# A change to a kernel

A Trainium2 kernel in raw Bass. Each change is traced through the code before it is run; then its result is given, and at the end why.

## The inputs

From the reference program:

~~~python
D_MODEL = 1024
BATCH = 1
SEQ = 512
DEPTH = 1
N_MIXERS = 2
N_META = 16
FOX_HEADS = 16
FOX_HEAD_DIM = D_MODEL // FOX_HEADS
FOX_Q_BLOCK = 128
HGRN_EXPAND = 128
HGRN_HEADS = D_MODEL // HGRN_EXPAND
HGRN_DK = HGRN_EXPAND
HGRN_DV = D_MODEL // HGRN_HEADS
HGRN_CHUNK = 64
FFN_HIDDEN = -(-8 * D_MODEL // (3 * 256)) * 256
N_FOX = (DEPTH + N_MIXERS - 1) // N_MIXERS
N_HGRN = DEPTH // N_MIXERS
EPS = 1e-6
GLA_HEADS = 4
GLA_DK = D_MODEL // 2 // GLA_HEADS
GLA_DV = D_MODEL // GLA_HEADS
GLA_GATE_RANK = 16
GLA_GATE_TAU = 16.0
GLA_CHUNK = 64
GLA_IN = 2 * GLA_HEADS * GLA_DK + GLA_HEADS * GLA_DV + GLA_GATE_RANK + GLA_HEADS * GLA_DV
MLA_HEADS = 8
MLA_NOPE = 128
MLA_ROPE = 64
MLA_V = D_MODEL // MLA_HEADS
MLA_Q_LORA = D_MODEL // 4
MLA_KV_LORA = D_MODEL // 8
MLA_IN = MLA_Q_LORA + MLA_KV_LORA + MLA_ROPE
MLA_SCALE = (MLA_NOPE + MLA_ROPE) ** -0.5
ROPE_THETA = 10000.0
Q_BLOCK = 128
MOE_GROUPS = 8
MOE_PER_GROUP = 8
MOE_EXPERTS = MOE_GROUPS * MOE_PER_GROUP
def setup_inputs(seed=0):
    out = dict(first_inputs(seed))
    for name, value in second_inputs(seed + 1).items():
        if name != "x":
            out[name + "_2"] = value
    return out
def setup_inputs(seed=0):
    import zlib
    import numpy as np
    out = dict(_drawn_inputs(seed))
    spreads = {}
    factors = {'attn_norm': 3.454, 'fox_q_norm': 5.936, 'fox_k_norm': 4.235, 'ffn_norm': 4.125}
    for name, (base, spread) in spreads.items():
        noise = np.random.default_rng([zlib.crc32(name.encode()), seed]).standard_normal(out[name].shape)
        drawn = base * np.exp(spread * noise) if base else spread * noise
        out[name] = __import__('jax').numpy.asarray(drawn.astype(out[name].dtype))
    for name, factor in factors.items():
        out[name] = (out[name] * factor).astype(out[name].dtype)
    return out
~~~

## The kernel

This version passes the check below. Parts that the changes do not touch are left out, as marked.

~~~python
from contextlib import ExitStack
import concourse.bass as bass
from concourse import mybir
F32 = mybir.dt.float32
F32R = mybir.dt.float32r
I32 = mybir.dt.int32
U32 = mybir.dt.uint32
ALU = mybir.AluOpType
ACT = mybir.ActivationFunctionType
AX = mybir.AxisListType.X
P = 128
EPS = 1e-6
# ... lines 13 to 15 left out
C = 32
# ... lines 17 to 19 left out
class Count:
    def __init__(self, eng, sem):
        self.eng, self.sem, self.n = eng, sem, 0
    def inc(self, ins):
        self.n += 1
        return ins.then_inc(self.sem, 1)
    def wait(self):
        self.eng.wait_ge(self.sem, self.n)
    def link(self, ins):
        self.inc(ins)
        self.wait()
# ... lines 31 to 33 left out
def program(nc, x, meta_tokens, attn_norm, ffn_norm, final_norm, fox_w_in, fox_b_f, fox_q_norm, fox_k_norm,
            fox_w_out, ffn_w_in, ffn_w_out, attn_norm_2, ffn_norm_2, final_norm_2, gla_w_in, gla_w_gate,
            gla_b_gate, gla_out_norm, gla_w_o, moe_w_group, moe_w_expert, moe_w1, moe_w3, moe_w2, out):
    _, SEQ, D = x.shape
    META = meta_tokens.shape[0]
    T = SEQ // P
# ... lines 40 to 55 left out
    EXPERTS = moe_w_expert.shape[2]
# ... lines 57 to 64 left out
    with ExitStack() as ctx:
        def sb(name, cols, dt=F32):
            return ctx.enter_context(nc.sbuf_tensor(name, [P, cols], dt))
        def sem(name):
            return ctx.enter_context(nc.semaphore(name))
        ps = ctx.enter_context(nc.psum_tensor("ps", [P, 8 * 512], F32))
        def bank(b, n=1):
            return ps[:, b * 512:(b + n) * 512]
# ... lines 73 to 77 left out
        xres_t = sb("xres", T * D)
        hT_t, hTr = with_halves("hT", KD * SEQ, 0, KD * SEQ)
        xn_t = sb("xn", T * D)
# ... lines 81 to 83 left out
        gainrow = sb("gainrow", D)
# ... lines 85 to 93 left out
        rstd = sb("rstd", 8)
# ... lines 95 to 103 left out
        tri, strict, ones, amask, gmask = (small(P) for _ in range(5))
# ... lines 105 to 114 left out
        xres = xres_t[:, :].rearrange("p (t d) -> p t d", t=T)
        hT = wring[:, W_SLOTS * 4096:].rearrange("p (k s) -> p k s", k=KD)
        hTh = [hTr[:, k * SEQ:(k + 1) * SEQ] for k in range(KD)]
        xn = xn_t[:, :].rearrange("p (t d) -> p t d", t=T)
# ... lines 119 to 123 left out
        at = [0]
# ... lines 125 to 196 left out
        s_row2 = sem("later_gainrow_in")
        s_cst = sem("constants_made")
        s_pool = sem("pool_self")
        s_ms = sem("mean_square_ready")
        s_pw = sem("root_taken")
        s_dve = sem("dve_self")
# ... lines 203 to 261 left out
        s_rt = sem("gla_rows_turned")
        s_rtA = sem("gla_rows_high_half")
        s_rtD = sem("gla_rows_low_half")
        s_hnrow = sem("moe_input_ready")
# ... lines 266 to 272 stand in the diff
        s_xw = sem("router_maxima")
        s_pre = sem("prefix_ready")
        s_cntc = sem("counts_out")
        s_tabs = sem("extra_blocks_counted")
# ... lines 277 to 283 left out
        s_M = sem("places_ready")
# ... lines 285 to 311 left out
        WG = gla_w_in[0].rearrange("(k p) n -> p k n", p=P)
        WGO = gla_w_o[0].rearrange("(k p) n -> p k n", p=P)
        tiles, tile_names, tile_at, tile_ready, tile_release = [], [], {}, {}, {}
# ... lines 315 to 318 left out
        def add_tile(name, cols, parts, release=None, ends=None, hold=None):
            w = len(tiles)
            slot = w % W_SLOTS
            k = max(a + n for a, n, _, _ in parts)
# ... lines 323 to 387 left out
        for name, c0, n in (("a", 2 * QK + D, 1), ("q", 0, 1), ("k", QK, 1), ("v", 2 * QK, 2), ("r", 2 * QK + D + RANK, 2)):
            for j in range(n):
# ... lines 390 to 395 left out
                parts = [(0, KD, 0, WG[:, :, c0 + j * 512:c0 + j * 512 + cols])]
# ... lines 397 to 406 left out
        NR = GROUPS + EXPERTS
# ... lines 408 to 412 left out
        def chunk_views(c):
# ... lines 414 to 418 left out
            if k is None:
                n = src.shape[1] * src.shape[2]
                return (src,) + tuple(wsplit[:, o + i * 512:o + i * 512 + n].rearrange("p (k n) -> p k n", k=src.shape[1]) for i in range(2))
# ... lines 422 to 424 left out
        def high_half(act, c):
# ... lines 426 to 442 left out
            act.copy(hi, src).then_inc(s_hi, 1)
# ... lines 444 to 458 left out
            t = c // 2
            n = 2 if t < T - 1 else 1
            return t * 2 * GH + (h + 1) * n if n == 1 else t * 2 * GH + 2 * h + c % 2 + 1
        ROW_BANKS = [(6, 7), (6, 7), (1, 2), (6, 7)]
# ... lines 463 to 468 stand in the diff
            return row_part(hTr[:, :], t, i)
        def row_low(t, i):
            return row_part(bigr[:, 12288:12288 + KD * SEQ], t, i)
        def row_bank(t, i):
# ... lines 473 to 511 left out
        R = BUNCH * C
        assert R == P and EXPERTS % BUNCH == 0
# ... lines 514 to 516 left out
        mhT = [arena[:, 256 + i * 64:256 + i * 64 + KF * C] for i in range(2)]
        place = arena[:, 384:384 + R]
        val, gate2, gate_more, vrel, vover, gates = (arena[:, 512 + i * 2 * T:512 + (i + 1) * 2 * T] for i in range(6))
# ... lines 520 to 528 left out
        def gate_inputs(g):
            at = 512 if isinstance(g, int) and g == 0 else 512 + 2 * T
# ... lines 531 to 553 left out
        ohs = rpart(T * EXPERTS, T)
        em = rpart(T * EXPERTS, T)
        rtm = rpart(T * EXPERTS, T)
        rpart(T * EXPERTS)
        iog, ioe, one64 = rpart(EXPERTS), rpart(EXPERTS), rpart(EXPERTS)
        cnt, ob, obs = (rpart(EXPERTS) for _ in range(3))
        gm8, em8 = rpart(8 * T, T), rpart(8 * T, T)
        gsel, gwt = rpart(T), rpart(T)
        gexp = rpart(T * GROUPS, T)
        esel, rk, stt, bl, q1 = (rpart(2 * T) for _ in range(5))
# ... lines 564 to 566 left out
        ohall = arena[:, 640 + T * NR:640 + T * NR + 2 * T * EXPERTS].rearrange("p (a n) -> p a n", a=2 * T)
        ohp = arena[:, 640 + T * NR + 3 * T * EXPERTS:640 + T * NR + 5 * T * EXPERTS].rearrange("p (a n) -> p a n", a=2 * T)
# ... lines 569 to 573 left out
        def _(sp):
            for t in range(T):
                sp.dma_start(xres[:, t, :], x[0, t * P:(t + 1) * P, :]).then_inc(s_x[t], 16)
# ... lines 577 to 581 left out
            for w, (slot, dmas, release) in enumerate(tiles):
# ... lines 583 to 586 left out
                elif name == "wo0":
                    sp.wait_ge(s_mB, first_of["f", 0] + 1)
                    sp.dma_start(gainrow[:, :], final_norm.rearrange("(a n) -> a n", a=1).to_broadcast([P, D])).then_inc(s_row, 16)
# ... lines 590 to 603 left out
                if w >= W_SLOTS:
                    sp.wait_ge(*tiles[w - W_SLOTS][2])
# ... lines 606 to 611 left out
                if w == 0:
                    sp.dma_start(fweights, W0[:, :, 4 * D + HEADS - C:4 * D + HEADS]).then_inc(s_wf, 16)
                if w == W_SLOTS - 1:
                    sp.dma_start(bf[:, :], fox_b_f.to_broadcast([P, HEADS])).then_inc(s_small, 16)
                    sp.dma_start(outn[:, :], gla_out_norm.to_broadcast([P, GV])).then_inc(s_small, 16)
                    sp.wait_ge(s_wz, 1)
                    for g in range(4):
                        sp.dma_start(wgate[g * C:g * C + RANK, :], gla_w_gate[0]).then_inc(s_small, 16)
# ... lines 620 to 659 left out
            for t in range(T):
                sp.wait_ge(s_fin, t + 1)
                if t < T - 1:
                    sp.dma_start(out[0, t * P:(t + 1) * P, :], xres[:, t, :]).then_inc(s_out, 16)
            for i in range(2):
                c = slice(i * (D // 2), (i + 1) * (D // 2))
                sp.wait_ge(s_fin, T + i)
                sp.dma_start(out[0, (T - 1) * P:T * P, c], xres[:, T - 1, c]).then_inc(s_out, 16)
            sp.wait_ge(s_out, 16 * (T + 1))
        @block.scalar
        def _(act):
# ... lines 671 to 689 left out
            def tp_out(n, gain):
                for k in range(KD):
                    act.wait_ge(s_tp, KD * n + (n > 0) + k + 1)
                    act.activation(hTh[k], bank(k), ACT.Copy, scale=gain[:, k:k + 1]).then_inc(s_tpA, 1)
# ... lines 694 to 715 left out
            def proj_out(tile):
                for u, (name, j, t, eng) in enumerate(unitsB):
# ... lines 718 to 720 left out
                    if eng == "A" and (name, j) == tile:
                        act.wait_ge(s_mB, u + 1)
                        if u < T:
                            act.wait_ge(s_pw, t + 2)
# ... lines 725 to 730 left out
                        else:
                            act.activation(qkvg[:, t, o:o + 512], bank(u % 8), ACT.Copy, scale=rstd[:, t:t + 1]).then_inc(s_eA, 1)
            g_at = chunk_at["g0"]
            def before_chunk(c):
# ... lines 735 to 750 left out
                if c == chunk_at["g1"] + KD - 1:
# ... lines 752 to 754 left out
                    act.activation(rsq[:, :], rsq[:, :], ACT.Exp, scale=-0.5).then_inc(s_hr, 1)
# ... lines 756 to 760 left out
            act.activation(KTm, bank(3)[:, 0:PAIRS * META], ACT.Copy, scale=kgain).then_inc(s_qkA, 1)
            def qk_out(p, i):
# ... lines 763 to 766 left out
                if i == 0:
                    act.activation(QT[p % 2], src, ACT.Copy, scale=qgain).then_inc(s_qkA, 1)
                else:
# ... lines 770 to 772 left out
                    act.activation(KT[p % 2][:, META:L], src, ACT.Copy, scale=kgain).then_inc(s_qkA, 1)
# ... lines 774 to 793 left out
            def out_high(p):
                act.wait_ge(s_prod, p + 1)
                act.copy(hTh[p], prod_o).then_inc(s_ohi, 1)
# ... lines 797 to 846 left out
            def gla_proj_out(kind):
                for u, (name, j, t, eng) in enumerate(unitsG):
                    if name == kind:
                        act.wait_ge(s_mG, u + 1)
                        if name == "q":
                            act.activation(qT[:, t, :], bank(u % 8), ACT.Copy, scale=float(GK) ** -0.5).then_inc(s_gA, 1)
# ... lines 853 to 859 left out
            def factors(h):
# ... lines 861 to 863 left out
                act.activation(Ex[0], D1, ACT.Exp, scale=1 / TAU).then_inc(s_gac, 1)
                act.activation(Ex[1], D1, ACT.Exp, scale=-1 / TAU).then_inc(s_gac, 1)
                act.activation(Ex[2], gg[:, h, :], ACT.Exp, scale=1 / TAU).then_inc(s_gac, 1)
                act.activation(Ex[3], D2, ACT.Exp, scale=1 / TAU).then_inc(s_gac, 1)
                act.activation(decay[:, h * NCH:(h + 1) * NCH].rearrange("p (c a) -> p c a", a=1),
                               gg[:, h, :].rearrange("p (c s) -> p c s", c=NCH)[:, :, CH - 1:CH],
                               ACT.Exp, scale=1 / TAU).then_inc(s_gac, 1)
            def before_gla(c):
# ... lines 872 to 879 left out
                for h, (j, k) in enumerate(HEAD_AT):
                    if c == chunk_at[f"gr{j}"] - ffn_end + k + CK_SLOTS:
                        act.wait_ge(s_gU, 2 * h + 1)
                        act.copy(kst[:, h, :, :], bank(headbank(h)).rearrange("p (t d) -> p t d", t=T)).then_inc(s_kst, 1)
# ... lines 884 to 891 left out
            def rows_out(t):
                for i in range(2):
                    act.wait_ge(s_rt, 2 * t + i + 1)
                    act.copy(row_high(t, i), row_bank(t, i)).then_inc(s_rtA, 1)
# ... lines 896 to 907 left out
            def row_squares(t):
                act.wait_ge(s_res, 29 + t)
                squares(5, t, xres[:, t, :])
            def turned_out(t):
                if t == 3:
                    act.wait_ge(s_lg, 2)
                for i in range(2):
                    act.wait_ge(s_tt, 2 * t + i + 1)
                    act.copy(tile_turned(t)[:, 4 * i:4 * i + 4, :], bank(TURN_BANKS[t % 2][i]).rearrange("p (k s) -> p k s", k=4)).then_inc(s_tc, 1)
            row_squares(0)
            row_squares(1)
            turned_out(0)
            row_squares(2)
            turned_out(1)
# ... lines 922 to 934 stand in the diff
            def xT_out(g, i, b):
                act.wait_ge(s_xTp, g * 2 + i + 1)
                act.copy(xeT[:, 4 * i:4 * i + 4, :].rearrange("p k r -> p (k r)"), bank(b)).then_inc(s_xT, 1)
            def placesT_out(g, i, b):
                act.wait_ge(s_ST, g + 1)
                act.copy(S4[i], bank(b)).then_inc(s_S4, 1)
# ... lines 941 to 945 left out
            def y_out(b, j, rows):
                act.wait_ge(s_my, b + 1)
                for n in range(2):
                    last = act.copy(rows[:, n * YG:(n + 1) * YG], bank(6 + j % 2)[n * C:(n + 1) * C, 0:YG])
                last.then_inc(s_myA, 1)
            def y_rows(b):
                return Y[b % BUNCH * C:(b % BUNCH + 1) * C, :]
# ... lines 953 to 956 left out
            def y_high(g, done, src, dst, gate):
# ... lines 958 to 960 left out
                act.activation(dst, src, ACT.Copy, scale=gate).then_inc(s_yh, 1)
# ... lines 962 to 969 left out
            for b in range(EXPERTS):
                g, r = divmod(b, BUNCH)
# ... lines 972 to 975 left out
                if b == EXPERTS - 1:
                    act.wait_ge(s_cm, 8 * (BUNCHES - 1))
                    act.wait_ge(s_gc, BUNCHES)
                    act.activation(gated_places, S4[(BUNCHES - 1) % 3].bitcast(F32), ACT.Copy, scale=gatecol[:, BUNCHES - 1:BUNCHES]).then_inc(s_S4g, 1)
# ... lines 980 to 1032 left out
        def _(pe):
# ... lines 1034 to 1224 left out
            def pv(p, half, between=None):
# ... lines 1226 to 1231 left out
                pe.matmul(bank(OB)[:, (i - 1) * P:(i + 1) * P], mv[:, p * P:(p + 1) * P], PTm[half], start=True, stop=False,
                          skip_group_check=True)
# ... lines 1234 to 1439 left out
            def state_updates(t):
                for h in range(GH):
                    for c in (2 * t, 2 * t + 1):
                        if c < NCH - 1:
                            if c >= 2:
                                pe.wait_ge(s_S2, (c - 2) * GH + (h | 1) + 1)
                            rows = slice(c % 2 * CH, (c % 2 + 1) * CH)
                            pe.matmul(ubank(h, c), kst[rows, h, t, :], gv[rows, t, h * GV:(h + 1) * GV],
                                      start=True, stop=True).then_inc(s_U, 1)
            def in_tile(t):
                for h in range(GH):
                    if t >= 2:
                        pe.wait_ge(s_go, (t - 2) * GH + (h | 1) + 1)
                    last = pe.matmul(obank(h, t), atm[:, h, t, :], gv[:, t, h * GV:(h + 1) * GV], start=(h % 2 == 0), stop=False,
                                     skip_group_check=True)
                    if t == 0:
                        last.then_inc(s_in, 1)
            def from_states(cs):
                for h in range(GH):
                    for c in cs:
                        rows = slice(c % 2 * CH, (c % 2 + 1) * CH)
                        pe.wait_ge(s_S2, (c - 1) * GH + h + 1)
                        pe.matmul(obank(h, c // 2)[rows, :], qiT[:, h, c * CH:(c + 1) * CH], St[:, h, c % 2, :],
                                  start=False, stop=(c % 2 == 1), skip_group_check=True).then_inc(s_in, 1)
# ... lines 1464 to 1477 left out
            def turned(t):
                pe.wait_ge(s_res, 28 + t + 1)
                for i in range(2):
                    wait(pe, s_tc, 2 * (t - 2) + i + 1)
                    for q in range(4):
                        k = 4 * i + q
                        last = pe.transpose(bank(TURN_BANKS[t % 2][i])[:, q * P:(q + 1) * P], xres[:, t, k * P:(k + 1) * P], ident[:, :])
                    last.then_inc(s_tt, 1)
            def logits(t):
                for k in range(KD):
                    if k % 4 == 0:
                        pe.wait_ge(s_tc, 2 * t + k // 4 + 1)
                    last = pe.matmul(bank(LOGIT_BANKS[t])[:, 0:NR], tile_turned(t)[:, k, :], rtw[:, k, :], start=(k == 0), stop=(k == KD - 1))
                last.then_inc(s_lg, 1)
            def first_pair():
                turned(0)
                turned(1)
                pe.wait_ge(s_rtg, 1)
                logits(0)
# ... lines 1497 to 1515 stand in the diff
                for t in range(T):
                    last = pe.matmul(bank(5)[:, 0:3], one_hots(g)[1][:, t, :], gate_inputs(g)[:, column(0, t), :], start=(t == 0), stop=(t == T - 1))
                last.then_inc(s_gcP, 1)
            def tokens(g, n, tiles=range(T)):
                pe.wait_ge(s_M, g * T + tiles[-1] + 1)
                for t in tiles:
                    last = pe.matmul(bank(n), one_hots(g)[1][:, t, :], xn[:, t, n * 512:(n + 1) * 512], start=(t == 0), stop=(t == T - 1))
                if t == T - 1:
                    last.then_inc(s_G, 1)
# ... lines 1525 to 1534 left out
            def gate_up(j, slot, r, ready):
                w13 = w13_slot(slot)
                o = bank(2 + j % 2)
                for k in range(KD):
# ... lines 1539 to 1541 left out
                    for i in range(4):
                        last = pe.matmul(o[i * C:(i + 1) * C, 0:2 * HG], xeT[:, k, r * C:(r + 1) * C], w[:, :, i // 2, :, i % 2],
                                         start=(k == 0), stop=(k == KD - 1), skip_group_check=True)
# ... lines 1545 to 1549 left out
            def hidden(j):
                for i in range(2):
                    r = slice(i * HG, (i + 1) * HG)
                    last = pe.matmul(bank(4)[r, 0:HG], mhid[j % 2], ident[:, r], start=True, stop=True, skip_group_check=True)
# ... lines 1554 to 1558 left out
            def down(j, slot):
                w2 = w2_slot(slot)
                for k in range(KF):
                    for n in range(4):
                        last = pe.matmul(bank(6 + j % 2)[n * C:(n + 1) * C, 0:YG], mhT[j % 2][:, k * C:(k + 1) * C], w2[:, k, n * YG:(n + 1) * YG],
                                         start=(k == 0), stop=(k == KF - 1), skip_group_check=True)
# ... lines 1565 to 1578 left out
            def by_token(i, place_rows, hi, lo, done):
                t, n = divmod(i, 2)
                v = place_rows[:, t * P:(t + 1) * P]
                pe.matmul(bank(n), v, lo[:, n * 512:(n + 1) * 512], start=True, stop=False)
                pe.matmul(bank(n), v, hi[:, n * 512:(n + 1) * 512], start=False, stop=True).then_inc(done, 1)
            def bunch_by_token(g, i):
                if i == 0:
                    pe.wait_ge(s_S4, g + 1)
# ... lines 1587 to 1601 stand in the diff
                g, r = divmod(b, BUNCH)
                more = g + 1 < BUNCHES
                if b == EXPERTS - 2:
                    pe.wait_ge(s_tabs, 1)
                    n_over = pe.value_load(ovf_i[0:1, SPILL:SPILL + 1], min_val=0, max_val=SPILL)
# ... lines 1607 to 1625 left out
                elif g == 0:
                    if b == 1:
                        expert_out(0)
                        tokens(1, 0)
                        pe.wait_ge(s_gates, 1)
                        gate_column(0)
                    elif b == 2:
                        expert_out(1)
                        tokens(1, 1)
# ... lines 1635 to 1642 left out
                elif r == 0:
                    if more:
                        wait(pe, s_add, 8 * (g - 2) + 7)
                        tokens(g + 1, 0)
# ... lines 1647 to 1719 left out
        def _(dve):
            me = Count(dve, s_dve)
            roots = Count(dve, s_ms)
            def rms_scale(dst, src, n):
                roots.inc(dve.tensor_scalar(dst, src, 1.0 / n, EPS, ALU.mult, ALU.add))
                dve.wait_ge(s_pw, roots.n)
# ... lines 1726 to 1733 left out
            def normed_tile(t, n_ss):
                dve.wait_ge(s_ss, n_ss)
                rms_scale(rstd[:, t:t + 1], ss[:, t:t + 1], D)
                dve.tensor_scalar(xn[:, t, :], xres[:, t, :], rstd[:, t:t + 1], None, ALU.mult).then_inc(s_xn, 1)
# ... lines 1738 to 1750 left out
            dve.wait_ge(s_pw, 1)
            dve.tensor_scalar(metan, metax, rstd[0:META, T:T + 1], None, ALU.mult).then_inc(s_xn, 1)
# ... lines 1753 to 1756 left out
            dve.tensor_scalar(qgain, qgain, float(HD) ** -0.5, None, ALU.mult).then_inc(s_gain, 1)
            tp_out(0, gcols[:, 0:KD])
            for t in range(T):
                dve.wait_ge(s_pw, t + 2)
                dve.tensor_scalar(diag[:, t * P:(t + 1) * P], ident[:, :], rstd[:, t:t + 1], None, ALU.mult).then_inc(s_diag, 1)
            dve.wait_ge(s_tp, KD + 1)
            dve.tensor_tensor(hTm, bank(7)[:, 0:KD * META].rearrange("p (k s) -> p k s", k=KD),
                              gcols[:, 0:KD].unsqueeze(2).to_broadcast([P, KD, META]), ALU.mult).then_inc(s_tpD, 1)
# ... lines 1765 to 1769 left out
            dve.tensor_reduce(sel[:, :], ident[:, :].rearrange("p (g n) -> p n g", g=4)[:, C - H:C, :], AX, ALU.add).then_inc(s_sel, 1)
            dve.wait_ge(s_rb, 1)
            dve.tensor_copy(rstd_of_token, bank(7)).then_inc(s_rb, 1)
            for u, (name, j, t, eng) in enumerate(unitsB):
# ... lines 1774 to 1782 left out
                elif name == "ft":
                    dve.wait_ge(s_small, 16 * 6)
                    dve.tensor_tensor(zf[0:META, T * H:], b[0:META, T * H:(T + 1) * H], bf[0:META, :], ALU.add)
                    dve.tensor_tensor(zf[:, 0:T * H].rearrange("p (t h) -> p t h", t=T), b[:, 0:T * H].rearrange("p (t h) -> p t h", t=T),
                                      bf[:, :].unsqueeze(1).to_broadcast([P, T, H]), ALU.add).then_inc(s_eD, 1)
# ... lines 1788 to 1803 left out
                else:
                    o = {"q": 0, "k": D, "v": 2 * D}[name] + j * 512
                    dve.tensor_scalar(qkvg[:, t, o:o + 512], b, rstd[:, t:t + 1], None, ALU.mult).then_inc(s_eD, 1)
                if (name, j, t) in (("q", 1, T - 1), ("g", 0, T - 1)):
                    for n in range(7) if name == "q" else range(7, 9):
                        rows = P if n < 8 else META
                        dve.wait_ge(s_sqh, n + 1)
                        dve.tensor_reduce(ssq[0:rows, n * H:(n + 1) * H], scr[n % 2][0:rows, :].rearrange("p (h d) -> p h d", h=H),
                                          AX, ALU.add).then_inc(s_rs, 1)
# ... lines 1813 to 1881 left out
            def norm_tile(n_ss, n_res):
                def norm(t):
# ... lines 1884 to 1886 left out
                    dve.tensor_scalar(xn[:, t, :], xres[:, t, :], rstd[:, t:t + 1], None, ALU.mult).then_inc(s_xn, 1)
# ... lines 1888 to 1903 left out
            def gained(t):
                dve.wait_ge(s_res, 16 + T + t + 1)
                dve.tensor_tensor(xn[:, t, :], xres[:, t, :], gainrow[:, :], ALU.mult).then_inc(s_yg, 1)
# ... lines 1907 to 1913 left out
            def second_row(t):
                dve.wait_ge(s_pw, root_at[0, t])
                dve.scalar_tensor_tensor(out=xres[:, t, :], in0=xres[:, t, :], scalar=rstd[:, t:t + 1], in1=gainrow[:, :],
                                         op0=ALU.mult, op1=ALU.mult).then_inc(s_x2, 1)
            def normed_row(t):
                dve.wait_ge(s_pw, root_at[1, t])
                dve.tensor_scalar(xn[:, t, :], xn[:, t, :], both[:, t:t + 1], None, ALU.mult).then_inc(s_xn, 1)
# ... lines 1921 to 1987 left out
            for h in range(GH):
                dve.wait_ge(s_gU, 2 * h + 2)
                dve.tensor_tensor(atm[:, h, :, :], bank(headbank(h) + 1).rearrange("p (t s) -> p t s", t=T),
                                  gmask[:, :].unsqueeze(1).to_broadcast([P, T, P]), ALU.mult).then_inc(s_atm, 1)
# ... lines 1992 to 2000 left out
            def gla_out(t, heads=range(GH)):
                dve.wait_ge(s_pw, out_root[t])
# ... lines 2003 to 2036 left out
            def moe_row(t):
                dve.wait_ge(s_row2, 16)
                dve.scalar_tensor_tensor(out=xn[:, t, :], in0=xres[:, t, :], scalar=rstd[:, t:t + 1], in1=gainrow[:, :],
                                         op0=ALU.mult, op1=ALU.mult).then_inc(s_hnrow, 1)
            def moe_scale(t):
                dve.wait_ge(s_res, 24 + T + t + 1)
                dve.wait_ge(s_ss, 17 + t + 1)
                roots.inc(dve.tensor_scalar(rstd[:, t:t + 1], ss[:, t:t + 1], 1.0 / D, EPS, ALU.mult, ALU.add))
            def moe_input(t):
                moe_scale(t)
                dve.wait_ge(s_pw, roots.n)
                moe_row(t)
            def output_added(j, t):
                dve.wait_ge(s_mO, 24 + j * T + t + 1)
                d = xres[:, t, j * 512:(j + 1) * 512]
                dve.tensor_tensor(d, d, bank(SUM_BANKS[j][t]), ALU.add).then_inc(s_res, 1)
            for t in range(T):
                output_added(0, t)
            for t in range(T - 1):
                output_added(1, t)
# ... lines 2057 to 2059 left out
            def over(v, n):
                return v.unsqueeze(1).to_broadcast([v.shape[0], n, v.shape[1]])
            def along(v, n):
                return v.unsqueeze(2).to_broadcast([v.shape[0], v.shape[1], n])
            def blocks_before(dst, v, less):
                me.link(dve.tensor_scalar(dst, v, 1.0 / C, 0.5 / C - 0.5 - less / C, ALU.mult, ALU.add))
# ... lines 2066 to 2110 stand in the diff
                    dve.wait_ge(s_E, g * T + t + 1)
                    dve.scalar_tensor_tensor(out=m[:, t, :], in0=place, scalar=v[:, column(1, t):column(1, t) + 1], in1=e0[:, t, :],
                                             op0=ALU.is_equal, op1=ALU.add).then_inc(s_M, 1)
                for t in tiles:
                    dve.tensor_scalar(e0[:, t, :], place, v[:, column(0, t):column(0, t) + 1], None, ALU.is_equal).then_inc(s_E, 1)
                    if t > tiles[0]:
                        second(t - 1)
                second(t)
            def bunch_choices(g):
# ... lines 2120 to 2122 left out
                if g:
                    me.link(dve.tensor_scalar(vrel, val, -float(R * g), None, ALU.add))
                choices(g, vrel if g else val)
            def places(g, col):
                v, g2, more = gate_sums(g)
                dve.wait_ge(s_gcP, g + 1)
                dve.tensor_scalar(first_here, v, placecol, None, ALU.is_equal).then_inc(s_gt, 1)
                dve.wait_ge(s_gt, g * 2 + 1)
                dve.tensor_tensor(gate_tmp, first_here, more, ALU.mult).then_inc(s_gt, 1)
                dve.wait_ge(s_gt, g * 2 + 2)
# ... lines 2133 to 2154 stand in the diff
            me.link(dve.tensor_tensor_scan(obe, one64, ob, 0.0, ALU.mult, ALU.add))
            me.inc(dve.tensor_copy(ovf_i[0:1, SPILL:SPILL + 1], obe[0:1, EXPERTS - 1:EXPERTS]))
            me.link(dve.tensor_tensor(obs, obe, ob, ALU.subtract))
            me.link(dve.tensor_tensor(ohp, ohall, over(obs, 2 * T), ALU.mult))
            me.link(dve.tensor_reduce(stt, ohp, AX, ALU.add))
            me.link(dve.tensor_scalar(q1, rk, C - 0.5, None, ALU.is_ge))
            me.link(dve.scalar_tensor_tensor(out=bl, in0=stt, scalar=EXPERTS - 1.0, in1=esel, op0=ALU.add, op1=ALU.subtract))
            me.link(dve.tensor_tensor(bl, bl, q1, ALU.mult))
            me.link(dve.tensor_tensor(bl, bl, esel, ALU.add))
# ... lines 2164 to 2170 stand in the diff
            me.link(dve.tensor_tensor(first_choices(gate2), by_choice(gates[:, 0:T]), by_choice(x1), ALU.mult))
            dve.tensor_tensor(first_choices(gate_more), by_choice(gates[:, 0:T]), first_choices(gate2), ALU.subtract).then_inc(s_gates, 1)
            def extra_blocks(b):
                if b == 1:
                    me.inc(dve.tensor_tensor(ovm[0:1, :, :], over(obe[0:1, :], SPILL), along(ovc[0:1, :], EXPERTS), ALU.is_lt))
                elif b == 2:
                    me.wait()
                    me.link(dve.tensor_reduce(ovf[0:1, 0:SPILL], ovm[0:1, :, :], AX, ALU.add))
# ... lines 2179 to 2184 left out
            def y_out(b, j, rows):
                dve.wait_ge(s_my, b + 1)
                for n in range(2, 4):
                    last = dve.tensor_copy(rows[:, n * YG:(n + 1) * YG], bank(6 + j % 2)[n * C:(n + 1) * C, 0:YG])
                last.then_inc(s_myD, 1)
            def y_of(b):
                if b % BUNCH == 0:
                    wait(dve, s_yl, b // BUNCH)
                y_out(b, b, Y[b % BUNCH * C:(b % BUNCH + 1) * C, :])
            def hT_out(b, j):
# ... lines 2195 to 2197 left out
                dve.tensor_copy(mhT[j % 2], bank(4)[:, 0:KF * C]).then_inc(s_mhTe, 1)
# ... lines 2199 to 2206 left out
            def added(i, ready, at, done):
                t, n = divmod(i, 2)
                d = xres[:, t, n * 512:(n + 1) * 512]
                dve.wait_ge(ready, at + 1)
# ... lines 2211 to 2215 left out
            for b in range(EXPERTS):
                g, r = divmod(b, BUNCH)
# ... lines 2218 to 2279 left out
            dve.wait_ge(s_row2, 32)
            def finish(t):
                dve.wait_ge(s_pw, roots.n)
# ... lines 2283 to 2298 left out
        def _(pool):
# ... lines 2300 to 2348 left out
            def masked_rows(p):
                for i in range(T):
                    pool.wait_ge(s_cb[p % 2][i], 16 * (p // 2 + 1))
                    own = cb[p % 2][i][:, :, KEYS[i] - P:KEYS[i]]
                    pool.tensor_tensor(own, own, amask[:, :].unsqueeze(1).to_broadcast([P, 2, P]), ALU.add).then_inc(s_cbm, 1)
# ... lines 2354 to 2364 left out
            pool.tensor_tensor(mk, mk, rsq[0:META, 8 * H:9 * H].unsqueeze(2).to_broadcast([META, H, HD]), ALU.mult).then_inc(s_kam, 1)
# ... lines 2366 to 2382 left out
            for t in range(T):
                root(both[:, t:t + 1])
                root(rstd[:, t:t + 1])
# ... lines 2386 to 2392 left out
            for h in range(GH):
                low_halves(ends[h - 1] if h else ffn_end + CK_SLOTS, ends[h])
                if h == 0:
                    pool.wait_ge(s_x2, T)
                    pool.dma_start(gainrow[:, :], ffn_norm_2.to_broadcast([P, D])).then_inc(s_row2, 16)
# ... lines 2398 to 2404 left out
            def gate_gained(t):
                pool.wait_ge(s_er, T + t + 1)
                v = gr[:, t, :].rearrange("p (h n) -> p h n", h=GH)
                pool.tensor_tensor(v, v, outn[:, :].unsqueeze(1).to_broadcast([P, GH, GV]), ALU.mult).then_inc(s_gr, 1)
# ... lines 2409 to 2417 left out
            pool.tensor_tensor(rtw, rtw, rgain.unsqueeze(2).to_broadcast([P, KD, NR]), ALU.mult).then_inc(s_rtg, 1)
            small = dict(base=0, allow_small_or_imprecise_dtypes=True)
            me.inc(pool.iota(iog, pattern=[[1, GROUPS], [0, PER]], channel_multiplier=0, **small))
            me.inc(pool.iota(ioe, pattern=[[1, EXPERTS]], channel_multiplier=0, **small))
            me.inc(pool.iota(place, pattern=[[1, R]], channel_multiplier=0, **small))
            me.inc(pool.iota(placecol, pattern=[[0, 1]], channel_multiplier=1, **small))
# ... lines 2424 to 2429 stand in the diff
_INS = ['x', 'meta_tokens', 'attn_norm', 'ffn_norm', 'final_norm', 'fox_w_in', 'fox_b_f', 'fox_q_norm', 'fox_k_norm',
        'fox_w_out', 'ffn_w_in', 'ffn_w_out', 'attn_norm_2', 'ffn_norm_2', 'final_norm_2', 'gla_w_in_2',
        'gla_w_gate_2', 'gla_b_gate_2', 'gla_out_norm_2', 'gla_w_o_2', 'moe_w_group_2', 'moe_w_expert_2',
        'moe_w1_2', 'moe_w3_2', 'moe_w2_2']
def kernel(**inputs):
# ... lines 2435 to 2440 left out
    for name in _INS:
        a = _np.ascontiguousarray(inputs[name])
        arrays[f"in_{name}_dram"] = a
        args.append(nc.dram_tensor(f"in_{name}_dram", a.shape, _mybir.dt.from_np(a.dtype), kind="ExternalInput").ap())
    args.append(nc.dram_tensor("out_0_dram", inputs["x"].shape, _mybir.dt.float32, kind="ExternalOutput").ap())
# ... lines 2446 to 2448 left out
~~~

## The check

Each version is built for the chip and then run in the instruction-level simulator with its race detector on. The run must end, and the outputs must be finite and agree with the reference within bounds. A version can fail by a data race, a semaphore race, a deadlock, NaN or inf, wrong values, a read of memory that it has not written, or a refusal by the build. The simulator fills memory that was never written with NaN and refuses most reads of bytes that still belong to an earlier tile.

## Change 1, to the kernel above

~~~diff
--- before.py
+++ after.py
@@ -266,7 +266,7 @@
         s_tt = sem("tile_turned")
         s_tc = sem("turned_tile_out")
         s_rtg = sem("router_weights_scaled")
-        s_rte = sem("router_exp")
+        s_rte = sem("last_row_scaled_then_router_exp")
         s_lg = sem("router_logits_by_token")
         s_oh = sem("one_hots_ready")
         s_gates = sem("gates_ready")
@@ -463,6 +463,7 @@
         SUM_BANKS = [(4, 5, 3, 0), (1, 2, 6, 7)]
         TURN_BANKS = [(0, 3), (4, 5)]
         LOGIT_BANKS = SUM_BANKS[1]
+        ROOTS_AHEAD_OF_ROUTER = 1 + 6 * T
         def row_part(v, t, i):
             return v.rearrange("p (k s) -> p k s", k=KD)[:, 4 * i:4 * i + 4, t * P:(t + 1) * P]
         def row_high(t, i):
@@ -922,13 +923,15 @@
             turned_out(2)
             row_squares(3)
             turned_out(3)
+            act.wait_ge(s_pw, ROOTS_AHEAD_OF_ROUTER)
+            act.activation(xn[:, T - 1, :], xres[:, T - 1, :], ACT.Copy, scale=rstd[:, T - 1:T]).then_inc(s_rte, 1)
             act.wait_ge(s_xw, 1)
             for t in range(T):
                 act.activation(gexp[:, t, :], lg[:, t, 0:GROUPS], ACT.Exp, bias=xw[:, t:t + 1],
                                accum_out=gwt[:, t:t + 1]).then_inc(s_rte, 1)
             act.activation(xw[:, T:2 * T], xw[:, T:2 * T], ACT.Exp).then_inc(s_rte, 1)
-            act.wait_ge(s_pre, 2)
-            act.copy(cnt, bank(LOGIT_BANKS[1])[:, 2 * EXPERTS:3 * EXPERTS]).then_inc(s_cntc, 1)
+            act.wait_ge(s_pre, 3)
+            act.copy(cnt, bank(LOGIT_BANKS[2])[:, EXPERTS:2 * EXPERTS]).then_inc(s_cntc, 1)
             def tokens_out(g, n):
                 act.wait_ge(s_G, g * 2 + n + 1)
                 act.copy(G[:, n * 512:(n + 1) * 512], bank(n)).then_inc(s_Ge, 1)
@@ -1497,19 +1500,19 @@
                 logits(1)
                 turned(2)
             out_projection(first_pair)
-            def added_up(p, parts):
+            def added_up(p, parts, start, stop):
                 for i, (m, v, at) in enumerate(parts):
                     n = v.shape[1]
                     last = pe.matmul(bank(LOGIT_BANKS[p])[:, at * EXPERTS:(at + n) * EXPERTS].rearrange("p (t n) -> p t n", t=n), m[:, :], v,
-                                     start=(i == 0 and at == 0), stop=(i == len(parts) - 1), skip_group_check=True)
+                                     start=(start and i == 0), stop=(stop and i == len(parts) - 1), skip_group_check=True)
                 return last
             def again(t, n):
                 return ohs[:, t, :].unsqueeze(1).to_broadcast([P, n, EXPERTS])
             pe.wait_ge(s_oh, 1)
-            added_up(0, [(strict, ohs[:, 0:2, :], 0), (ones, ohs[:, 0:1, :], 1)]).then_inc(s_pre, 1)
+            added_up(0, [(strict, ohs[:, 0:2, :], 0), (ones, ohs[:, 0:1, :], 1)], True, True).then_inc(s_pre, 1)
             logits(2)
             turned(3)
-            added_up(1, [(ones, again(0, 3), 0), (ones, again(1, 3), 0)])
+            added_up(1, [(ones, ohs[:, 0:1, :], 0), (ones, ohs[:, 1:2, :], 0)], True, False)
             logits(3)
             def gate_column(g):
                 pe.wait_ge(s_M, T * g + T)
@@ -1587,15 +1590,20 @@
                     pe.wait_ge(s_yl, g + 1)
                 wait(pe, s_add, 8 * g + i - 1)
                 by_token(i, S4[g % 3], Yhi, Ylo, s_cm)
-            pe.wait_ge(s_hnrow, T)
-            tokens(0, 0, range(0, 2))
             pe.wait_ge(s_oh, 2)
-            added_up(1, [(ones, again(2, 2), 1), (strict, ohs[:, 2:4, :], 0), (ones, ohs[:, 3:4, :], 2)]).then_inc(s_pre, 1)
-            tokens(0, 1, range(0, 2))
-            tokens(0, 0, range(2, 4))
-            tokens(0, 1, range(2, 4))
+            added_up(1, [(strict, ohs[:, 2:3, :], 0)], False, True).then_inc(s_pre, 1)
+            added_up(2, [(ones, again(0, 2), 0), (ones, again(1, 2), 0), (ones, again(2, 2), 0)], True, False)
+            pe.wait_ge(s_hnrow, 2)
+            tokens(0, 0, (0, 1))
+            pe.wait_ge(s_oh, 3)
+            added_up(2, [(strict, ohs[:, 3:4, :], 0), (ones, ohs[:, 3:4, :], 1)], False, True).then_inc(s_pre, 1)
+            tokens(0, 1, (0, 1))
+            for t in (2, 3):
+                pe.wait_ge(s_hnrow, t + 1)
+                tokens(0, 0, (t,))
+                tokens(0, 1, (t,))
+            pe.wait_ge(s_cntc, 1)
             placesT(0, 6)
-            pe.wait_ge(s_cntc, 1)
             xT(0, 0, 5)
             xT(0, 1, 7)
             for b in range(EXPERTS):
@@ -2066,45 +2074,51 @@
                 me.link(dve.tensor_scalar(dst, dst, 1.5 * 2 ** 23, None, ALU.add))
                 me.link(dve.tensor_scalar(dst, dst, -1.5 * 2 ** 23, None, ALU.add))
             dve.wait_ge(s_cst, 2)
-            def picks(p):
-                ts = slice(2 * p, 2 * p + 2)
-                four = slice(4 * p, 4 * p + 4)
-                for t in (2 * p, 2 * p + 1):
+            def picks(tiles):
+                a, n = tiles[0], len(tiles)
+                ts = slice(a, a + n)
+                for t in tiles:
                     dve.wait_ge(s_lg, t + 1)
                     me.inc(dve.tensor_scalar(lg[:, t, :], bank(LOGIT_BANKS[t])[:, 0:NR], rstd[:, t:t + 1], None, ALU.mult))
                 me.wait()
-                for t in (2 * p, 2 * p + 1):
+                for t in tiles:
                     me.inc(dve.max(gm8[:, t, :], lg[:, t, 0:GROUPS]))
                 me.wait()
-                for t in (2 * p, 2 * p + 1):
+                for t in tiles:
                     me.inc(dve.max_index(gi_u[:, t * 8:t * 8 + 8], gm8[:, t, :], lg[:, t, 0:GROUPS]))
                 me.wait()
                 me.link(dve.tensor_copy(gsel[:, ts], gi_u[:, :].rearrange("p (t n) -> p t n", t=T)[:, ts, 0]))
-                me.link(dve.tensor_tensor(rtm[:, ts, :], over(iog, 2), along(gsel[:, ts], EXPERTS), ALU.not_equal))
+                me.link(dve.tensor_tensor(rtm[:, ts, :], over(iog, n), along(gsel[:, ts], EXPERTS), ALU.not_equal))
                 me.link(dve.scalar_tensor_tensor(out=em[:, ts, :], in0=rtm[:, ts, :], scalar=NEG, in1=lg[:, ts, GROUPS:NR],
                                                  op0=ALU.mult, op1=ALU.add))
-                for t in (2 * p, 2 * p + 1):
+                for t in tiles:
                     me.inc(dve.max(em8[:, t, :], em[:, t, :]))
                 me.wait()
-                for t in (2 * p, 2 * p + 1):
+                for t in tiles:
                     me.inc(dve.max_index(ei_u[:, t * 8:t * 8 + 8], em8[:, t, :], em[:, t, :]))
                 me.wait()
                 picked = ei_u[:, :].rearrange("p (t n) -> p n t", t=T)[:, 0:2, ts]
-                me.link(dve.tensor_tensor(ohall[:, four, :].rearrange("p (k t) n -> p k t n", k=2),
-                                          ioe.unsqueeze(1).unsqueeze(1).to_broadcast([P, 2, 2, EXPERTS]),
-                                          picked.unsqueeze(3).to_broadcast([P, 2, 2, EXPERTS]), ALU.is_equal))
-                dve.tensor_tensor(ohs[:, ts, :], ohall[:, 4 * p:4 * p + 2, :], ohall[:, 4 * p + 2:4 * p + 4, :], ALU.add).then_inc(s_oh, 1)
-                me.inc(dve.tensor_copy(esel[:, four].rearrange("p (k t) -> p k t", k=2), picked))
-            def ranks(p):
-                four = slice(4 * p, 4 * p + 4)
-                dve.wait_ge(s_pre, p + 1)
-                me.link(dve.tensor_tensor(ohp[:, four, :].rearrange("p (k t) n -> p k (t n)", k=2),
-                                          ohall[:, four, :].rearrange("p (k t) n -> p k (t n)", k=2),
-                                          over(bank(LOGIT_BANKS[p])[:, 0:2 * EXPERTS], 2), ALU.mult))
-                me.link(dve.tensor_reduce(rk[:, four], ohp[:, four, :], AX, ALU.add))
-                me.inc(dve.tensor_scalar(q1[:, four], rk[:, four], C - 0.5, 2.0 * C * EXPERTS, ALU.is_ge, ALU.mult))
-                me.link(dve.scalar_tensor_tensor(out=val[:, four], in0=esel[:, four], scalar=float(C), in1=rk[:, four], op0=ALU.mult, op1=ALU.add))
-                me.link(dve.tensor_tensor(val[:, four], val[:, four], q1[:, four], ALU.add))
+                chosen = of_tiles(ohall, tiles)
+                me.link(dve.tensor_tensor(chosen, ioe.unsqueeze(1).unsqueeze(1).to_broadcast([P, 2, n, EXPERTS]),
+                                          picked.unsqueeze(3).to_broadcast([P, 2, n, EXPERTS]), ALU.is_equal))
+                dve.tensor_tensor(ohs[:, ts, :], chosen[:, 0, :, :], chosen[:, 1, :, :], ALU.add).then_inc(s_oh, 1)
+                me.inc(dve.tensor_copy(of_tiles(esel, tiles), picked))
+            def of_tiles(v, tiles):
+                p, i = divmod(tiles[0], 2)
+                four = v[:, 4 * p:4 * p + 4]
+                four = four.rearrange("p (k t) n -> p k t n", k=2) if len(v.shape) == 3 else four.rearrange("p (k t) -> p k t", k=2)
+                return four[:, :, i:i + len(tiles)]
+            def ranks(tiles, b, prefixes):
+                n = len(tiles)
+                r, q, w = of_tiles(rk, tiles), of_tiles(q1, tiles), of_tiles(val, tiles)
+                before = bank(LOGIT_BANKS[b])[:, 0:n * EXPERTS].rearrange("p (t n) -> p t n", t=n)
+                dve.wait_ge(s_pre, prefixes)
+                me.link(dve.tensor_tensor(of_tiles(ohp, tiles), of_tiles(ohall, tiles),
+                                          before.unsqueeze(1).to_broadcast([P, 2, n, EXPERTS]), ALU.mult))
+                me.link(dve.tensor_reduce(r, of_tiles(ohp, tiles), AX, ALU.add))
+                me.inc(dve.tensor_scalar(q, r, C - 0.5, 2.0 * C * EXPERTS, ALU.is_ge, ALU.mult))
+                me.link(dve.scalar_tensor_tensor(out=w, in0=of_tiles(esel, tiles), scalar=float(C), in1=r, op0=ALU.mult, op1=ALU.add))
+                me.link(dve.tensor_tensor(w, w, q, ALU.add))
             def choices(g, v, tiles=range(T)):
                 e0, m = one_hots(g)
                 def second(t):
@@ -2133,22 +2147,23 @@
                 dve.tensor_tensor(col, gate_tmp, g2, ALU.add).then_inc(s_gc, 1)
             def bunch_places(g):
                 places(g, gatecol[:, g:g + 1])
-            for p in range(2):
-                picks(p)
-                if p == 0:
-                    output_added(1, T - 1)
-                ranks(p)
-                if p == 0:
-                    moe_scale(T - 1)
-                choices(0, val, range(2 * p, 2 * p + 2))
-                if p == 0:
-                    dve.wait_ge(s_pw, roots.n)
-                    moe_row(T - 1)
+            picks((0, 1))
+            output_added(1, T - 1)
+            ranks((0, 1), 0, 1)
+            moe_scale(T - 1)
+            assert roots.n == ROOTS_AHEAD_OF_ROUTER
+            choices(0, val, (0, 1))
+            picks((2,))
+            picks((3,))
             me.inc(dve.memset(one64, 1.0))
             x1 = xw[:, T:2 * T]
             me.inc(dve.tensor_scalar(xw[:, 0:T], gm8[:, :, 0], -1.0, None, ALU.mult))
             me.wait()
             dve.tensor_tensor(x1, em8[:, :, 1], em8[:, :, 0], ALU.subtract).then_inc(s_xw, 1)
+            ranks((2,), 1, 2)
+            choices(0, val, (2,))
+            ranks((3,), 2, 3)
+            choices(0, val, (3,))
             dve.wait_ge(s_cntc, 1)
             blocks_before(ob, cnt, 1)
             me.link(dve.tensor_scalar(ob, ob, 0.0, None, ALU.max))
@@ -2164,7 +2179,7 @@
             me.link(dve.scalar_tensor_tensor(out=vover, in0=bl, scalar=float(C), in1=rk, op0=ALU.mult, op1=ALU.add))
             me.inc(dve.tensor_scalar(vover, vover, -float(C * EXPERTS), None, ALU.add))
             bunch_choices(1)
-            dve.wait_ge(s_rte, T + 1)
+            dve.wait_ge(s_rte, T + 2)
             me.link(dve.tensor_scalar(gsel, x1, 1.0, None, ALU.add))
             me.link(dve.tensor_tensor(gsel, gsel, gwt, ALU.mult))
             me.link(dve.reciprocal(gates[:, 0:T], gsel))
@@ -2424,6 +2439,9 @@
             me.link(pool.iota(ovc, pattern=[[1, SPILL]], channel_multiplier=0, **small))
             pool.tensor_scalar(ovc, ovc, 0.5, None, ALU.add).then_inc(s_cst, 1)
             row_roots()
+            pool.wait_ge(s_row2, 16)
+            pool.wait_ge(s_rte, 1)
+            pool.tensor_tensor(xn[:, T - 1, :], xn[:, T - 1, :], gainrow[:, :], ALU.mult).then_inc(s_hnrow, 1)
             pool.wait_ge(s_hnrow, T)
             pool.dma_start(gainrow[:, :], final_norm_2.rearrange("(a n) -> a n", a=1).to_broadcast([P, D])).then_inc(s_row2, 16)
             row_roots()
~~~

### Trace

1. The diff, hunk by hunk.
- `s_rte`: label only.
- New constant `ROOTS_AHEAD_OF_ROUTER = 1 + 6 * T`, 25 for T = 4.
- ScalarE: waits `s_pw` 25, writes `xn[:, 3, :]`, increments `s_rte`. The counts copy now waits `s_pre` 3 and reads bank 6, columns 64:128.
- PE: `added_up` takes start and stop. Prefixes lie in bank 1 (tiles 0, 1), bank 2 (tile 2) and bank 6 (tile 3 and total). Tokens wait per tile, and `s_cntc` is awaited before `placesT(0, 6)`.
- VectorE: `picks`, `ranks` and `choices` run over tile lists. `s_xw` is raised before the last ranks. `moe_row(T - 1)` is gone. The wait on `s_rte` becomes T + 2.
- Pool: multiplies `xn[:, 3, :]` by `gainrow` and increments `s_hnrow`.

2. Does 25 match the roots? The printed users are: meta 1, fox rows 4, ffn rows 4, `both` and `rstd` 8, GLA output roots 4, MoE rows 4. That sums to 25. The printed `assert roots.n == ROOTS_AHEAD_OF_ROUTER` tests it at build. Some root sites are left out, but the sum agrees.

3. Is the ScalarE input ready? `output_added(1, 3)` raises `s_res` to 32. `moe_scale(3)` waits `s_res` 32 and `s_ss` 21, then raises `s_ms`. Pool takes the root and raises `s_pw` to 25. ScalarE waits exactly that, so both xres and rstd are complete. The row-3 squares that `s_ss` 21 needs stand earlier in the ScalarE queue, so there is no cycle.

4. `s_rte` arithmetic: 1 for the row, 4 for the gate exponentials, 1 for x1, total 6 = T + 2. All are ScalarE increments in FIFO order. Pool's wait for 1 can be met only by the row copy.

5. `s_hnrow` now has two writers: VectorE for rows 0 to 2, Pool for row 3. Could Pool's increment stand in for row 1 or 2 at PE's waits for 2 or 3? Pool follows `s_rte` 1, which follows `s_pw` 25, which follows `moe_scale(3)`. The three `moe_input` calls, which call `moe_row`, are in left-out lines ahead of `picks`. VectorE is strict FIFO and linked waits lie between. Pool's increment is therefore the fourth. The gain product reads ScalarE data after a semaphore, and the `gainrow` reload waits `s_hnrow` 4, after every reader including Pool's own. `final_norm_2` cannot overwrite it early.

6. Prefix values. Bank 1: tile 0 = strict·oh0, tile 1 = strict·oh1 + ones·oh0. Bank 2: start on ones·oh0, then ones·oh1, later strict·oh2 with start False. Only `logits(3)` (bank 7) comes between, so the bits in bank 2 stay set and the sum accumulates. Bank 6: ones·(oh0+oh1+oh2) in both 64-column blocks, start only on the first matmul, which covers all 128 columns. Then strict·oh3 goes to block 0 and ones·oh3 to block 1. Block 1 is the total that `cnt` reads. The values are right.

7. Are the overwritten banks drained? Bank 2 held logits(1), read before `s_oh` 1. Bank 6 held logits(2), read by `picks((2,))` before `s_oh` 2. Bank 7 is written after `turned(3)` waits `s_res` 32. Tokens write bank 0, whose turned tile was consumed by the `s_tc` waits in `logits(2)`, and bank 1, after `s_M` 2, hence after `ranks((0, 1), 0, 1)` read it. `placesT(0, 6)` follows `s_cntc` 1 and `s_M` 4, so both readers of bank 6 are done.

8. Layout of `of_tiles`. Tile 2: p = 1, i = 0, columns 4 and 6. Tile 3: columns 5 and 7. The old `four` slice put k·2 + t%2 at the same places, so `column(k, t)` still fits. Shapes for n = 1: chosen [P,2,1,64], before [P,2,1,64], reduce output [P,2,1]. For n = 2 there are three free dims, as the old comparison had. One PSUM input per VectorE instruction holds. `of_tiles` is defined before the first call.

9. `choices(0, val, (2,))`: `s_E` reaches 3, `second(2)` waits 3, `s_M` becomes 3. Tile 3 makes 4. In tokens, start is only at t = 0 and `s_G` rises at t = 3 for n = 0 and then n = 1, giving 1 and 2 as `tokens_out` expects.

10. Deadlock walk. PE: `s_oh` 1, logits(2), turned(3), logits(3), `s_oh` 2, `s_pre` 2, `s_hnrow` 2 and `s_M` 2, `s_oh` 3, `s_pre` 3, then tile 2, tile 3. After `moe_scale(T - 1)`, VectorE reaches `s_oh` 2 and 3 with only `s_lg` 3 and 4 needed, then `s_xw`, then `s_pre` 2 and 3. ScalarE needs `s_pw` 25, `s_xw`, `s_pre` 3. Pool needs its roots, then `s_rte` 1. Every wait points backwards, so nothing cycles.

11. In-place x1: VectorE writes it, ScalarE exponentiates it after `s_xw`, VectorE reads it after `s_rte` 6. `gm8` and `em8` are complete for all four tiles before `s_xw`, through the `me.wait()` calls.

12. Who shares bank 6 after `s_pre` 3? ScalarE's `act.copy(cnt, ...)` reads columns 64:128 and VectorE's `ranks((3,), 2, 3)` reads 0:64, both over all partitions. Formerly `s_xw` was raised after `ranks(1)`, and ScalarE waited it before copying, which ordered the two reads. Now `s_xw` comes before the ranks, and only PE's `s_pre` releases each. Nothing orders them. The Trainium skill's page on PSUM says two engines reading one bank and quadrant at once also collide on the chip. As memory hazards they are two reads of disjoint columns with no write between, so the values stay defined for an ordinary race analysis. Whether this check's detector counts read against read is not shown by any printed line. This stays open.

13. Weighing. Values, counts, bank reuse and cross-engine waits on `xn` row 3 all close; the riskiest new write is Pool's in-place product, closed by `pool.wait_ge(s_rte, 1)` and PE's `s_hnrow` 4. The one unclosed place is the pair of unordered reads of bank 6, which would be reported as a bank conflict if reads are compared. A pass is forecast as somewhat more likely, with the bank conflict as the rival.

Verdict before the run: it passes the check (chance of passing: 60 in 100).

### Result

The version failed with a data race.

~~~text
RaceCondition: Single-core race (core 0)
READ(rstd) without proper synchronization with prior op WRITE(rstd) which is Pool instruction #453, but this READ is only synchronized with Pool instructions through #452.
Prior Instruction I-16005 :  PL TensorTensor wait:S[mean_square_ready]>=25 out=[dt.float32@rstd_set+3:[[8, 128], [1, 1]]] in=[dt.float32@rstd_set+3:[[8, 128], [1, 1]], dt.float32@half_set:[[8, 128], [1, 1]]] op=AluOpType.pow  update:S[root_taken]++1
Current Instruction I-13572 : DVE TensorScalarPtr wait:S[router_logits_by_token]>=4 out=[dt.float32@arena_set+856:[[6144, 128], [1, 72]]] in=[dt.float32@ps_set+3584:[[4096, 128], [1, 72]], dt.float32@rstd_set+3:[[8, 128], [1, 1]]] op0=AluOpType.mult reverse0=False op1=AluOpType.bypass reverse1=False apply_transpose=False is_tensor_scalar_addr=False is_scalar_tensor_tensor=False is_tensor_tensor_scan=False negate_second_output=False  update:S[dve_self]++1
~~~

## Trying a fix

The message pairs Pool #453, the pow that waits `mean_square_ready` 25 and writes rstd column 3, with the VectorE scaling of logits that waits `router_logits_by_token` 4: `picks((3,))` reading `rstd[:, 3:4]`. VectorE requests this root in `moe_scale(T - 1)`. Formerly `dve.wait_ge(s_pw, roots.n)` before `moe_row(T - 1)` preceded the second picks. The change deleted that wait with the row; the new wait on 25 stands on ScalarE, and `s_lg` 4 says nothing of Pool's root 25. Restoring VectorE's wait repairs it; directly before `picks((3,))` is its latest place, leaving tiles 0 to 2 free. The same slip of a lost order is step 12's: moving `s_xw` freed the copy of `cnt` from VectorE's reads. `s_M` T follows the last rank and restores it.

~~~diff
--- before.py
+++ after.py
@@ -932,4 +932,5 @@
             act.activation(xw[:, T:2 * T], xw[:, T:2 * T], ACT.Exp).then_inc(s_rte, 1)
             act.wait_ge(s_pre, 3)
+            act.wait_ge(s_M, T)
             act.copy(cnt, bank(LOGIT_BANKS[2])[:, EXPERTS:2 * EXPERTS]).then_inc(s_cntc, 1)
             def tokens_out(g, n):
@@ -2155,4 +2156,5 @@
             choices(0, val, (0, 1))
             picks((2,))
+            dve.wait_ge(s_pw, roots.n)
             picks((3,))
             me.inc(dve.memset(one64, 1.0))
~~~

`roots.n` is 25, already requested, so Pool's root completes before the read and needs nothing from `picks((3,))`. ScalarE's wait on `s_M` 4 needs only `choices` of tile 3, which stands before VectorE's wait on `s_cntc`; later `s_M` increments follow that wait, so neither a cycle nor a semaphore race arises. The remaining risk is a second fault around Pool's new row product or left-out uses of the banks. A pass is likely. Chance of passing: 85 in 100.

The patched version passed the check.

The run confirms that the restored `dve.wait_ge(s_pw, roots.n)` closes the reported race; the patched version was not run on a chip. That wait cures the fault. `act.wait_ge(s_M, T)`, which no run tested alone, gives up the overlap of the count copy with the last ranks and choices. It also waits for `choices`, which does not read bank 6, so a wait for an increment at the ranks' product would be enough. That Pool's root needs nothing from `picks((3,))` rests on `row_roots`, whose lines are left out; the passing run, which ended, agrees with it.

## Why change 1 failed

By the Trainium skill's overview page, engines run in parallel and are ordered only through semaphores. The wait that the row product needed also covered the later `picks`, as `dve.wait_ge(s_pw, roots.n)` stood ahead of them in the same queue. A chip is exposed too: if Pool is late, VectorE multiplies by the mean square plus `EPS` instead of its inverse root, and the last tile's gates are wrong (not run).

The trace in hindsight. Step 10 passed over the place: it says VectorE reaches `s_oh` 2 and 3 "with only `s_lg` 3 and 4 needed". It used that to rule out a deadlock and did not ask who completes `rstd[:, 3:4]`. Step 1 noted that `moe_row(T - 1)` was gone but not the wait that the diff removes with it. Step 3 checked the root for ScalarE alone. Listing the other readers of `rstd` would have led to `picks`.

Step 13 then called the bank 6 reads "the one unclosed place", which was false. Step 12 saw correctly that those reads had lost their order and named the collision, but it weighed the values as defined for an ordinary race analysis. The Trainium skill's PSUM page says that ScalarE and VectorE reads of one bank and quadrant at the same time collide and mostly return wrong data. The patched version lacks this fault: `act.wait_ge(s_M, T)` puts the count copy after the last ranks. The failing run's message does not report that pair.

To carry over. When work that followed a semaphore wait moves to another engine and the wait goes with it, list every later read or write that the wait also ordered, here the read of the per-row scale by `picks`, and find for each an order that still holds.
